# A change to a kernel

A Trainium2 kernel in Tile for eight cores. Each change is traced through the code before it is run; then its result is given, and at the end why.

## The inputs

From the reference program:

~~~python
D_MODEL = 2048
BATCH = 1
SEQ = 256
DEPTH = 1
RET_HEADS = 4
RET_QK_DIM = 64
RET_V_DIM = 128
RET_WIDTH = RET_HEADS * RET_V_DIM
RET_CHUNK = 128
RET_COLS = 2 * RET_HEADS * RET_QK_DIM + 2 * RET_WIDTH
RWKV_HEADS = 8
RWKV_HEAD_DIM = 64
RWKV_WIDTH = RWKV_HEADS * RWKV_HEAD_DIM
RWKV_DECAY_RANK = 96
RWKV_A_RANK = 96
RWKV_GATE_RANK = 256
RWKV_GN_EPS = 64e-5
RWKV_COLS = 3 * RWKV_WIDTH + RWKV_DECAY_RANK + RWKV_A_RANK + RWKV_GATE_RANK
MOBA_HEADS = 8
MOBA_HEAD_DIM = 128
MOBA_WIDTH = MOBA_HEADS * MOBA_HEAD_DIM
MOBA_BLOCK = 256
MOBA_TOPK = 3
MOBA_Q_CHUNK = 32
MOBA_COLS = 3 * MOBA_WIDTH
NEG_INF = -1e30
MIX_WIDTH = RET_WIDTH + RWKV_WIDTH + MOBA_WIDTH
IN_COLS = RET_COLS + RWKV_COLS + MOBA_COLS
D_FF = 5632
CONV_WIDTH = 3
NORM_EPS = 1e-6
kernel_name = "hybrid_retention_rwkv7_moba_convffn_trunk"
_drawn_inputs = setup_float32
def setup_float32(seed: int = 0) -> dict:
    key = jax.random.key(0)
    ks = jax.random.split(key, 24)
    D, L = D_MODEL, DEPTH
    f32 = jnp.float32
    def nrm(k, shape, scale):
        return jax.random.normal(k, shape, f32) * scale
    ratio = (jnp.arange(RWKV_WIDTH, dtype=f32) / (RWKV_WIDTH - 1)) ** 0.85
    return {
        "x": nrm(ks[0], (BATCH, SEQ, D), 1.0),
        "c": nrm(ks[1], (BATCH, D), 1.0),
        "w_in": nrm(ks[2], (L, D, IN_COLS), D ** -0.5),
        "w_out": nrm(ks[3], (L, MIX_WIDTH, D), MIX_WIDTH ** -0.5),
        "rwkv_mu": jax.random.uniform(ks[4], (L, RWKV_COLS), f32),
        "rwkv_w0": (-6.5 + 5.0 * ratio)[None, :] + nrm(ks[5], (L, RWKV_WIDTH), 0.1),
        "rwkv_w_up": nrm(ks[6], (L, RWKV_DECAY_RANK, RWKV_WIDTH), 0.1 * RWKV_DECAY_RANK ** -0.5),
        "rwkv_a0": nrm(ks[7], (L, RWKV_WIDTH), 0.1),
        "rwkv_a_up": nrm(ks[8], (L, RWKV_A_RANK, RWKV_WIDTH), RWKV_A_RANK ** -0.5),
        "rwkv_g_up": nrm(ks[9], (L, RWKV_GATE_RANK, RWKV_WIDTH), RWKV_GATE_RANK ** -0.5),
        "rwkv_k_k": 0.85 + nrm(ks[10], (L, RWKV_WIDTH), 0.05),
        "rwkv_k_a": 1.0 + nrm(ks[11], (L, RWKV_WIDTH), 0.05),
        "rwkv_r_k": -0.04 + nrm(ks[12], (L, RWKV_HEADS, RWKV_HEAD_DIM), 0.1),
        "rwkv_ln_w": 1.0 + nrm(ks[13], (L, RWKV_WIDTH), 0.05),
        "rwkv_ln_b": nrm(ks[14], (L, RWKV_WIDTH), 0.02),
        "w_ffn_up": nrm(ks[15], (L, D, 2 * D_FF), D ** -0.5),
        "ffn_conv_w": nrm(ks[16], (L, CONV_WIDTH, 2 * D_FF), CONV_WIDTH ** -0.5),
        "ffn_conv_b": nrm(ks[17], (L, 2 * D_FF), 0.02),
        "w_ffn_down": nrm(ks[18], (L, D_FF, D), D_FF ** -0.5),
        "w_ada": nrm(ks[19], (L, D, 6 * D), 0.5 * D ** -0.5),
        "b_ada": nrm(ks[20], (L, 6 * D), 0.02),
        "norm_mix": 1.0 + nrm(ks[21], (L, D), 0.05),
        "norm_ffn": 1.0 + nrm(ks[22], (L, D), 0.05),
        "norm_final": 1.0 + nrm(ks[23], (D,), 0.05),
    }
def setup_float32(seed=0):
    import zlib
    import numpy as np
    out = dict(_drawn_inputs(seed))
    spreads = {}
    factors = {'rwkv_w_up': 64.0,
     'rwkv_a0': 8.0,
     'rwkv_k_k': 200.0,
     'rwkv_k_a': 8.0,
     'rwkv_ln_w': 64.0,
     'rwkv_ln_b': 200.0,
     'ffn_conv_b': 27.508,
     'norm_mix': 3.893,
     'norm_ffn': 10.114}
    for name, (base, spread) in spreads.items():
        noise = np.random.default_rng([zlib.crc32(name.encode()), seed]).standard_normal(out[name].shape)
        drawn = base * np.exp(spread * noise) if base else spread * noise
        out[name] = __import__('jax').numpy.asarray(drawn.astype(out[name].dtype))
    for name, factor in factors.items():
        out[name] = (out[name] * factor).astype(out[name].dtype)
    return out
def setup_inputs():
    return {k: jnp.asarray(v).astype(jnp.bfloat16) for k, v in setup_float32(0).items()}
~~~

## The kernel

This version passes the check below. Parts that the changes do not touch are left out, as marked.

~~~python
import math
import numpy as np
import ml_dtypes
from concourse import bass, mybir
F32 = mybir.dt.float32
BF = mybir.dt.bfloat16
ALU = mybir.AluOpType
ACTF = mybir.ActivationFunctionType
AX = mybir.AxisListType
D = 2048
NK = 16
EPS = 1e-6
GN_EPS = 64e-5
DFF = 5632
FS = DFF // 8
RET_COLS = 1536
RW0 = RET_COLS
LR0 = RW0 + 1536
MO0 = RET_COLS + 1984
CW = math.exp(-0.5)
COL = (0, 128, 320, 448, 576)
TAIL = 256
def input_shard_spec():
    return {}
def _tables():
    i = np.arange(128)
    s, t = i[:, None], i[None, :]
    tri_i = (s <= t).astype(np.float64) - (s <= 63)
    tri_e = (s < t).astype(np.float64) - (s <= 63)
    mk = np.stack([i >= 64, i < 64], 1)
    shm = (t == s + 1).astype(np.float64) - (s == t)
# ... lines 32 to 37 stand in the diff
    lg = np.log1p(-np.exp2(-5.0 - h))
    dt_ = np.arange(256)[None, :] - i[:, None]
    ret = np.where(dt_ >= 0, np.exp(lg[:, None, None] * np.maximum(dt_, 0)), 0.0) * 64 ** -0.5
    sl = np.exp2(-8.0 * np.arange(1, 9) / 8)
    dd = 128 + i[:, None] - np.arange(256)[None, :]
    ali = np.where(dd >= 0, -sl[:, None, None] * dd, -1e30)
    return bf, lv, ret.astype(np.float32), ali.astype(np.float32)
def kernel(tc, ins, outs):
# ... lines 46 to 56 left out
    win = ins["w_in"][0]
# ... lines 58 to 61 left out
    with tc.sbuf_pool(name="sb", bufs=1) as P, tc.sbuf_pool(name="ar", bufs=1) as AR, tc.psum_pool(name="ps", bufs=1) as PS:
        _n = [0]
        def sb(shape, dt=BF, tag=None, bufs=None):
            _n[0] += 1
            nm = f"t{_n[0]}"
            kw = {} if bufs is None else {"bufs": bufs}
            return P.tile(shape, dt, name=nm, tag=tag or nm, **kw)
        def ar(shape, off, dt=BF, tag=None, bufs=1):
            _n[0] += 1
            return AR.tile(shape, dt, name=f"a{_n[0]}", tag=tag or f"a{_n[0]}", offset=off, bufs=bufs)
        def ps(tag, bufs, dt=F32):
            _n[0] += 1
            return PS.tile([128, 512 if dt == F32 else 1024], dt, name=f"p{_n[0]}", tag=tag, bufs=bufs)
        mm = lambda dt=F32: ps("mm", 3, dt)
        rw = lambda dt=F32: ps("rw", 3, dt)
        ms = lambda dt=F32: ps("ms", 2, dt)
        V, S, PE = nc.vector, nc.scalar, nc.tensor
        def rsqrt(dst, src):
            S.activation(dst, src, ACTF.Ln)
            S.activation(dst, dst, ACTF.Exp, scale=-0.5)
        kc = sb([128, 3], F32)
        for j, v in enumerate((1.0, EPS, GN_EPS)):
            V.memset(kc[:, j:j + 1], v)
        def sigmoid(dst, src, scale=-1.0):
            n = dst.shape[0]
            S.activation(dst, src, ACTF.Exp, scale=scale)
            S.activation(dst, dst, ACTF.Ln, bias=kc[0:n, 0:1])
            S.activation(dst, dst, ACTF.Exp, scale=-1.0)
        ab_mine = sb([128, 4], F32)
        ab_all = sb([128, 8, 4], F32)
# ... lines 92 to 98 stand in the diff
        rkvr = bigA[:, 0:3072].rearrange("p (r f) -> p r f", r=8)
        retr = bigA[:, 3072:7168].rearrange("p (r f) -> p r f", r=8)
        bigB = sb([128, 6144])
        hT_all = bigB[:, 0:4096].rearrange("p (r s f) -> p r s f", r=8, s=2)
        mo_mine = sb([128, 256])
        mo_all = sb([128, 8, 256])
# ... lines 105 to 107 left out
        wo_mine = sb([64, 256])
# ... lines 109 to 112 left out
        act_mine = [ar([128, 256], A2 + 20480 + 512 * j) for j in range(5)] + [ar([64, 256], A2 + 20480 + 2560)]
        act_all = [bigB[:, j * 2048:(j + 1) * 2048].rearrange("p (r f) -> p r f", r=8) for j in range(3)] + [mo_all[:], ro_[:], wo_[:, 4:8]]
# ... lines 115 to 120 left out
        lrp = ar([56, 8, 256], A3)
        rkvp = ar([128, 8, 2, 3, 64], A3 + 4096)
        retp = ar([128, 8, 2, 4, 64], A3 + 10240)
# ... lines 124 to 127 left out
        def ld(dst, src, gate=None, depth=3):
            d = nc.sync.dma_start(out=dst, in_=src)
            if gate is not None:
                after(d, gate)
            if depth and len(recent) >= depth:
                after(d, recent[-depth])
            recent.append(d)
            return d
        gq = nc.gpsimd
        aq = nc.scalar
        sends = [lr_all, bigA, bigB, mo_all, ro_, wo_, sq_all, ss_all, rss_all]
        NSEM = 23
        with tc.collective(replica_groups=G, shared_outs=[t[:] for t in sends], sems=NSEM) as cc, tc.manual_schedule():
            _s = [0]
            def gather(dst, src, pat, a2a=False):
                sem = cc.sems[_s[0]]
                _s[0] += 1
                kw = {"rearrange": pat} if a2a else {"repeat": pat}
                if "j" in pat:
                    kw["sizes"] = {"j": 4}
                inc = cc.remote_dma_broadcast_einops(dst, src, remote_sem=sem, **kw)
                cc.wait_inc(sem, inc, acquire=[dst])
            S.preload_act_table_set("natural_log_exp_and_others")
            xs = sb([128, 2, 256])
# ... lines 152 to 162 stand in the diff
                    src = wada[:, ds(pid * 256 + off, 256)].rearrange("(p k) c -> p k c", p=128)
                    ld(ada1[:, kq * 4:(kq + 1) * 4, j, :], src[:, kq * 4:(kq + 1) * 4, :], depth=0)
            adaload(0)
            adaload(1)
            pc8 = ar([8, 256], A0 + 23296)
# ... lines 168 to 171 left out
            for a in range(2):
                last = S.activation(junk[:, a, :], xs[:, a, :], ACTF.Square, accum_out=ss_mine[:, a:a + 1])
            gather(ss_all[:], ss_mine[:], "R p f -> S p R f")
            g0 = last
            for kq in (2, 3):
                for j, off in enumerate((0, 2048)):
                    src = wada[:, ds(pid * 256 + off, 256)].rearrange("(p k) c -> p k c", p=128)
                    ld(ada1[:, kq * 4:(kq + 1) * 4, j, :], src[:, kq * 4:(kq + 1) * 4, :], gate=g0, depth=0)
            w_in = ar([128, 2, 3520], A1)
            w_mo = ar([128, NK, 3, 128], A1 + 14080)
            def mload(q, h, gate=None, depth=3):
                src = win[:, ds(pid * 128 + MO0 + q * 1024, 128)].rearrange("(k p) c -> p k c", p=128)
                ld(w_mo[:, h * 8:h * 8 + 8, q, :], src[:, h * 8:h * 8 + 8], gate=gate, depth=depth)
            wsrc = win[ds(pid * 256, 256), :].rearrange("(s p) c -> p s c", p=128)
            def wload(c0, n, gate=None):
                return ld(w_in[:, :, c0:c0 + n], wsrc[:, :, c0:c0 + n], gate=gate, depth=0)
            wload(LR0, 448)
            for q in range(3):
                wload(RW0 + q * 512, 512)
            for q in range(3):
                wload(q * 512, 512)
            ada2 = ar([128, 16, 3, 256], A2)
            ada_src = lambda off: wada[:, ds(pid * 256 + off, 256)].rearrange("(p k) c -> p k c", p=128)
            def ada2load(j, h, gate=None, depth=3):
                ld(ada2[:, h * 8:h * 8 + 8, j, :], ada_src((4096, 6144, 8192)[j])[:, h * 8:h * 8 + 8, :], gate=gate, depth=depth)
# ... lines 197 to 204 left out
            mu_lr = sb([56, 1])
# ... lines 206 to 226 left out
            prow2 = sb([1, 512])
            cvr = ar([4, 2, FS], A3 + 26624)
            cth = sb([128, 16], F32)
            sigmoid(cth[:], c_sb[:])
            ca = sb([128, 16])
            V.tensor_mul(ca[:], cth[:], c_sb[:])
            pw = ms()
            for i_ in range(16):
                PE.matmul(pw[:], lhsT=IDN, rhs=cb[:, 0:512], start=True, stop=True)
            colp = sb([128, 2, 8], F32)
            p = ms(BF)
            for s_ in range(2):
                PE.transpose(p[:, s_ * 8:s_ * 8 + 8], pc8[:, s_ * 128:(s_ + 1) * 128], IDN[0:8, 0:8])
            V.tensor_copy(colp[:].rearrange("p s j -> p (s j)"), p[:, 0:16])
            bcol = lambda j: colp[:, :, j]
            ONB = sb([1, 128])
            V.memset(ONB[:], 1.0)
            pm1 = ms()
            def mod1(ks):
                for k in ks:
                    for j in range(4):
                        PE.matmul(pm1[:, j:j + 1], lhsT=ada1[:, k, j // 2, (j % 2) * 128:(j % 2) * 128 + 128],
                                  rhs=ca[:, k:k + 1], start=(k == 0 and j == 0), stop=(k == NK - 1 and j == 3), skip_group_check=True)
# ... lines 250 to 252 left out
            S.activation(rstd[:], rstd[:], ACTF.Ln, scale=1.0 / D, bias=kc[:, 1:2])
            S.activation(rstd[:], rstd[:], ACTF.Exp, scale=-0.5)
# ... lines 255 to 257 left out
            px = mm(BF)
            for s_ in range(2):
                for a in range(2):
                    PE.transpose(px[:, s_ * 256 + a * 128:s_ * 256 + a * 128 + 128], xn[:, a, s_ * 128:(s_ + 1) * 128], IDN)
            def warm(n):
                pw = mm()
                for i_ in range(n):
                    PE.matmul(pw[:], lhsT=IDN, rhs=cb[:, 0:512], start=True, stop=True)
            warm(1)
# ... lines 267 to 272 stand in the diff
            V.scalar_tensor_tensor(A1c[:], m1[:, 2:4], 1.0, bcol(6), op0=ALU.add, op1=ALU.mult)
# ... lines 274 to 279 stand in the diff
                return V.tensor_copy(dst, src) if _e[0] % 2 else S.copy(dst, src)
            def proj(out, lhs, rhs):
                for s_ in range(2):
                    PE.matmul(out, lhsT=lhs(s_), rhs=rhs(s_), start=(s_ == 0), stop=(s_ == 1))
            def reduce8(out, src, idn=IDN, rs=range(8)):
                for R in rs:
                    PE.matmul(out, lhsT=idn, rhs=src[:, R, :], start=(R == 0), stop=(R == 7))
            tok = lambda a: (lambda s_: hT[:, s_, a * 128:(a + 1) * 128])
            for S2 in range(4):
                p = mm()
                for h in range(2):
# ... lines 291 to 309 stand in the diff
            def ret_part(a, g_, ev):
                p = mm()
                proj(p[:], tok(a), lambda s_: w_in[:, s_, g_ * 512:g_ * 512 + 512])
                if g_ == 0:
                    for q in range(2):
                        dst = retp[:, :, a, q, :].rearrange("p (h j) c -> p h j c", j=2)
                        src = p[:, q * 256:(q + 1) * 256].rearrange("p (h c) -> p h c", h=4).unsqueeze(2).to_broadcast([128, 4, 2, 64])
                        ev(dst, src)
                else:
                    _g["re"] = ev(retp[:, :, a, 1 + g_, :], p[:].rearrange("p (r c) -> p r c", r=8))
            _g = {}
            def f_prb():
                for lo, hi in ((0, 512), (512, 640)):
# ... lines 323 to 330 stand in the diff
                for f in later:
                    f()
                later.clear()
                for f in fs_:
                    f()
# ... lines 336 to 338 left out
            def f_mq(q, c):
                if c == 0:
                    W["q"] = mm()
                for k in range(c * 4, c * 4 + 4):
                    PE.matmul(W["q"][:, 0:256], lhsT=w_mo[:, k, q, :], rhs=hk(k), start=(k == 0), stop=(k == 15))
                if c == 3:
                    w_ = W["q"]
                    S.copy(qkT[:, q, :], w_[:, 0:256])
            def f_mv(a, c):
                if c == 0 and a == 0:
                    W["v"] = mm()
                for k in range(c * 8, c * 8 + 8):
                    PE.matmul(W["v"][:, a * 128:(a + 1) * 128], lhsT=hk(k)[:, a * 128:(a + 1) * 128], rhs=w_mo[:, k, 2, :], start=(k == 0), stop=(k == 15))
                if c and a:
                    S.copy(mv_[:].rearrange("p a c -> p (a c)"), W["v"][:, 0:256])
            g2w = ar([128, 16, 256], A1 + 16384)
            wo_m = ar([128, 8, 256], A1)
# ... lines 356 to 361 stand in the diff
                ld(wo_w[:], wout_d[512:1024, ds(pid * 256, 256)].rearrange("(p j) c -> p j c", j=4))
                ups = lambda h: wup_d[:, ds(pid * FS + h * DFF, FS)].rearrange("(k p) c -> p k c", p=128)
# ... lines 364 to 374 stand in the diff
            def f_conv():
                p = ms(BF)
                for g in range(12):
                    h, c0 = (g // 5, COL[g % 5]) if g < 10 else (g - 10, TAIL)
                    o = p[:, g * 4:g * 4 + 4] if g < 10 else p[(g - 10) * 64:(g - 9) * 64, 40:44]
                    PE.transpose(o, cvr[:, h, c0:c0 + (128 if g < 10 else 64)], IDN[0:4, 0:4])
# ... lines 381 to 387 stand in the diff
            rqT = sb([64, 2, 256])
            rP0, rP1 = sb([128, 256]), sb([128, 128])
            rth = sb([128, 2, 64], F32)
            ro = sb([128, 2, 64], F32)
            rs = sb([128, 2], F32)
            rob = sb([128, 2, 64])
            rg, rv = rqg[:, :, 192:256], rqg[:, :, 128:192]
            def f_ret0(q):
                if q == 0:
                    W["p"] = mm()
                reduce8(W["p"][:], retr, rs=range(2 * q, 2 * q + 2))
                if q == 3:
                    S.copy(rqg[:].rearrange("p a c -> p (a c)"), W["p"][:])
            def f_ret2():
                p = mm(BF)
                for a in range(2):
                    for q in range(2):
                        PE.transpose(p[0:64, (q * 2 + a) * 128:(q * 2 + a + 1) * 128], rqg[:, a, q * 64:(q + 1) * 64], IDN)
                S.copy(rqT[:].rearrange("p q t -> p (q t)"), p[0:64, 0:512])
                S.activation(rth[:], rg, ACTF.Exp, scale=-1.0)
            def f_ret2b():
                S.activation(rth[:], rth[:], ACTF.Ln, bias=kc[:, 0:1])
                S.activation(rth[:], rth[:], ACTF.Exp, scale=-1.0)
            def f_ret3():
                p = mm()
# ... lines 413 to 416 left out
                gq.tensor_tensor(rth[:], rth[:], rg, op=ALU.mult)
            def f_ret4():
                p = mm()
# ... lines 420 to 424 left out
                def ev():
                    for a in range(2):
                        jk = sb([128, 64], F32, tag="rjk", bufs=2)
                        S.activation(jk[:], p[:, a * 64:(a + 1) * 64], ACTF.Square, accum_out=rss_mine[:, a:a + 1])
                    gather(rss_all[:], rss_mine[:], "R p f -> S p R f")
                    V.tensor_tensor(ro[:], p[:, 0:128].rearrange("p (a c) -> p a c", a=2), rth[:], op=ALU.mult)
# ... lines 431 to 463 left out
            def f_mo4():
                p = mm(BF)
                PE.transpose(p[:, 0:128], Pm[:, 0, 0:128], IDN)
                PE.transpose(p[:, 128:256], Pm[:, 1, 0:128], IDN)
                PE.transpose(p[:, 256:384], Pm[:, 1, 128:256], IDN)
                S.copy(PmT[:], p[:, 0:384])
            def f_mo5():
                p = mm()
                PE.matmul(p[:, 0:256], lhsT=mv_[:, 0, :], rhs=PmT[:, 0:256], start=True, stop=False, skip_group_check=True)
                PE.matmul(p[:, 128:256], lhsT=mv_[:, 1, :], rhs=PmT[:, 256:384], start=False, stop=True, skip_group_check=True)
                S.copy(mo_mine[:], p[:, 0:256])
                gather(mo_all[:], mo_mine[:], "R p f -> S p R f")
# ... lines 476 to 478 left out
            def f_mod2(j, s_):
                if s_ == 0:
                    W["m2"] = ms()
                p = W["m2"]
                for k in range(NK):
                    PE.matmul(p[:, s_:s_ + 1], lhsT=ada2[:, k, j, s_ * 128:(s_ + 1) * 128], rhs=ca[:, k:k + 1],
                              start=(k == 0), stop=(k == NK - 1))
                if s_ == 0:
                    return
                V.tensor_tensor(m2[:, j, :], p[:, 0:2], bcol(2 + j), op=ALU.add)
                if j == 2:
                    V.scalar_tensor_tensor(A2m[:], SC2, 1.0, bcol(7), op0=ALU.add, op1=ALU.mult)
                    V.tensor_tensor(GA[:], G1, A2m[:], op=ALU.mult)
                    for t_ in range(2):
                        gq.tensor_scalar(xA[:, t_, :], xsT[:, t_, :], A2m[:, t_:t_ + 1], None, op0=ALU.mult)
                        V.tensor_copy(x1_mine[:, t_, 256:257], SH2[:, t_:t_ + 1])
                        V.memset(x1_mine[:, t_, 257:258], 0.0)
            xsT = ar([128, 2, 256], A3 + 24576, F32)
            xA = ar([128, 2, 256], A2 + 8192, F32)
            GA = sb([128, 2], F32)
            def f_xsT():
                p = mm(BF)
                for s_ in range(2):
                    for a in range(2):
                        PE.transpose(p[:, s_ * 256 + a * 128:s_ * 256 + a * 128 + 128], xs[:, a, s_ * 128:(s_ + 1) * 128], IDN)
# ... lines 504 to 513 stand in the diff
            def late_loads(gate):
                mload(1, 1, gate, 0)
                mload(2, 0)
                mload(2, 1)
                nc.sync.dma_start(out=prow2[:, 0:256], in_=ins["b_ada"][0][ds(pid * 256 + 10240, 256)].unsqueeze(0))
                nc.sync.dma_start(out=prow2[:, 256:512], in_=ins["norm_final"][ds(pid * 256, 256)].unsqueeze(0))
# ... lines 520 to 524 left out
            def f_rp(a, g_, ev):
                ret_part(a, g_, ev)
                if a and g_ == 2:
                    gather(retr, retp[:].rearrange("p r a q c -> p r (a q c)"), "R p S f -> S p R f", a2a=True)
                    late_loads(_g["re"])
            vc, sc_ = V.tensor_copy, S.copy
            L = lambda f, *a: (lambda: f(*a))
            mod2 = lambda j: [L(f_mod2, j, 0), L(f_mod2, j, 1)]
            sched = [
                [L(f_rp, 0, 0, vc), L(f_rp, 0, 1, sc_)],
                [L(f_rp, 0, 2, vc), L(f_rp, 1, 0, sc_)],
                [L(f_rp, 1, 1, vc), L(f_rp, 1, 2, sc_)],
                [L(f_mq, 0, c) for c in range(3)],
                [L(f_mq, 0, 3), L(f_mq, 1, 0), L(f_mq, 1, 1)],
                [L(f_ret0, 0), L(f_ret0, 1)],
                [L(f_ret0, 2), L(f_ret0, 3)],
                [f_ret2],
                [f_ret2b, L(f_mq, 1, 2)],
                [L(f_mq, 1, 3), f_ret3],
                [L(f_mo3, 0), L(f_mo3, 1), f_ret4],
                [L(f_mv, 0, 0), L(f_mo3b, 0)],
                [L(f_mv, 0, 1), L(f_mo3b, 1)],
# ... lines 547 to 561 stand in the diff
                V.scalar_tensor_tensor(lx[:, 1:256], plr[0:56, 0:255], mu_lrf[:], lx[:, 1:256], op0=ALU.mult, op1=ALU.add)
                sigmoid(lt[:], lx[:], lrc[:, 1:2])
                gq.tensor_scalar(lx[:], lx[:], lrc[:, 2:3], lrc[:, 3:4], op0=ALU.mult, op1=ALU.add)
                yield 2
# ... lines 566 to 572 stand in the diff
                p = rw()
# ... lines 574 to 591 stand in the diff
                sigmoid(sg[:, :, 0:64], puv[:, :, 0:64])
                sigmoid(sg[:, :, 64:128], puv[:, :, 64:128])
                gt = ar([128, 2, 64], A3 + 1024, F32)
                S.copy(gt[:], puv[:, :, 128:192])
                bc = lambda t: t.unsqueeze(1).to_broadcast([128, 2, 64])
                _t = [A3 + 3072]
# ... lines 598 to 602 left out
                V.tensor_tensor(kkr[:], k_, bc(kk_r), op=ALU.mult)
# ... lines 604 to 609 left out
                V.tensor_tensor(sgl[:], sg[:, :, 0:64], sgh[:], op=ALU.subtract)
                rsqrt(kn[:], kn[:])
                yield 2
                pl = ms()
                for i_, (m_, o0) in enumerate(((TRI_E, 0), (TRI_I, 128))):
                    for t_ in (sgh, sgl):
                        PE.matmul(pl[:, o0:o0 + 128], lhsT=m_, rhs=t_[:], start=(t_ is sgh), stop=(t_ is sgl))
                for n_, (t_, a) in enumerate(((sgh, 0), (sgh, 1), (sgl, 0), (sgl, 1))):
                    PE.matmul(pl[0:64, 256:257], lhsT=t_[:, a, :], rhs=MK[:, a:a + 1], start=(n_ == 0), stop=(n_ == 3))
                E_pr, E_ng, E_ps = (ar([128, 2, 64], A3 + 1536 + 512 * i_, F32) for i_ in range(3))
                v2 = lambda ap: ap.rearrange("p (a c) -> p a c", a=2)
                S.activation(E_pr[:], v2(pl[:, 0:128]), ACTF.Exp, scale=-CW)
                S.activation(E_ng[:], v2(pl[:, 128:256]), ACTF.Exp, scale=CW)
                S.activation(E_ps[:], v2(pl[:, 128:256]), ACTF.Exp, scale=-CW)
                Fd = sb([64, 1], F32)
                S.activation(Fd[:], pl[0:64, 256:257], ACTF.Exp, scale=-CW)
                a_ = sg[:, :, 64:128]
                kk = t64()
                V.tensor_tensor(kk[:], kkr[:], kn[:].unsqueeze(2).to_broadcast([128, 2, 64]), op=ALU.mult)
# ... lines 629 to 801 left out
                S.copy(PT[:], p2[:, 0:128])
                yield 1
# ... lines 804 to 809 left out
                def outp(a):
                    py = pys[a]
                    PE.matmul(py[:, 0:64], lhsT=MrkT[:, a, :], rhs=v_[:, a, :], start=True, stop=False)
# ... lines 813 to 816 left out
                def norm(a):
# ... lines 818 to 820 left out
                    S.activation(yr[:, a:a + 1], ymv[:, a, 1:2], ACTF.Ln, bias=kc[:, 2:3])
                    S.activation(yr[:, a:a + 1], yr[:, a:a + 1], ACTF.Exp, scale=-0.5)
                    V.scalar_tensor_tensor(yn[:, a, :], py[:, 0:64], ymv[:, a, 0:1], lwg[:, a, :], op0=ALU.subtract, op1=ALU.mult)
                outp(0)
                norm(0)
                yield 1
                outp(1)
                norm(1)
                pw_ = ms(BF)
                for a in range(2):
                    V.scalar_tensor_tensor(yo[:, a, :], yn[:, a, :], yr[:, a:a + 1], bvg[:, a, :], op0=ALU.mult, op1=ALU.add)
                yield 1
                for a in range(2):
                    PE.transpose(pw_[0:64, a * 128:(a + 1) * 128], yo[:, a, :], IDN)
                V.tensor_copy(wo_mine[:], pw_[0:64, 0:256])
                gather(wo_all, wo_mine[:], "R (p j) f -> S (R p) j f")
                yield 100
            for _ in rwkv():
                run_slot(sched.pop(0))
            run_slot([])
            x1T = ar([128, 2, 256], A2 + 2048, F32)
            sqx = sb([128, 2, 256])
            ONC = sb([128, 1])
# ... lines 844 to 871 stand in the diff
                ld(w_dn[:, :, j, :], gate=gsq if j == 0 else None, src=wdn_d.rearrange("(r f) c -> f r c", f=FS)[COL[j]:COL[j] + 128, :, ds(pid * 256, 256)], depth=4)
# ... lines 873 to 880 stand in the diff
            def up_mm(lhs):
                p = mm()
                for i_, k in enumerate((*range(0, NK, 2), *range(1, NK, 2))):
                    PE.matmul(p[:, 0:257], lhsT=lhs(k), rhs=x1_all[:, k % 2, k // 2, 0:257], start=(i_ == 0), stop=(i_ == NK - 1))
                return p
            def conv_a(g, p):
                u = ar([128, 258], A2 + 18432, BF, tag="u", bufs=3)
                c2 = sb([128, 1], F32, tag="c2", bufs=3)
                t_ = ar([128, 256], A2 + 14336, F32, tag="cvt", bufs=4)
                V.tensor_tensor(u[:, 2:258], p[:, 0:256], rbc[:], op=ALU.mult)
                V.scalar_tensor_tensor(c2[:], p[:, 256:257], csum[:, g:g + 1], cw[:, g, 3:4], op0=ALU.mult, op1=ALU.add)
                S.activation(u[:, 0:2], p[:, 256:257].to_broadcast([128, 2]), ACTF.Copy, scale=-1.0)
                S.activation(t_[:], u[:, 2:258], ACTF.Identity, scale=cw[:, g, 2:3], bias=c2[:])
                return g, u, t_
            def conv_b(x):
                g, u, t_ = x
                V.scalar_tensor_tensor(t_[:], u[:, 1:257], cw[:, g, 1:2], t_[:], op0=ALU.mult, op1=ALU.add)
                V.scalar_tensor_tensor(t_[:], u[:, 0:256], cw[:, g, 0:1], t_[:], op0=ALU.mult, op1=ALU.add)
                return t_
            def glu_a(gg, n):
                th = ar([128, 256], A2 + 8192, F32, tag="th", bufs=2)
                S.activation(th[0:n, :], gg, ACTF.Silu)
                return th
            def glu_b(j, th, vv, n):
                V.tensor_tensor(act_mine[j][:], th[0:n, :], vv, op=ALU.mult)
                gather(act_all[j], act_mine[j][:], "R p f -> S p R f" if j < 5 else "R (p j) f -> S (R p) j f")
            def down(j, a, acc, first, last):
                wd = (lambda R: w_dn[:, R, j, :]) if j < 5 else (lambda R: w_dn5[:, R, :])
                n = 8 if j < 5 else 4
                for R in range(n):
                    PE.matmul(acc[:, 0:256], lhsT=act_all[j][:, R, a * 128:(a + 1) * 128], rhs=wd(R),
                              start=(first and R == 0), stop=(last and R == n - 1))
            folds = list(range(8))
            def fold():
                for R in (folds.pop(0), folds.pop(0)) if folds else ():
                    gq.tensor_tensor(w_dn[:, R, 4, :], w_dn[:, R, 4, :], g2r[:], op=ALU.mult)
            w_cols = lambda h, j: (lambda k: w_up[:, k, h, COL[j]:COL[j] + 128])
# ... lines 918 to 921 left out
            def up_pair(j):
# ... lines 923 to 933 left out
                pend.append(fin1)
                pend.append(lambda: glu_b(j, st["th"], st["tv"][:], 128))
            def up_tail():
# ... lines 937 to 939 left out
                def fin1():
                    st["t"] = conv_b(xt_)
                    st["g"] = ar([64, 256], A3 + 28672, F32)
                    S.activation(st["g"][:], st["t"][64:128, :], ACTF.Silu)
                pend.append(fin1)
                pend.append(lambda: glu_b(5, st["g"], st["t"][0:64, :], 64))
            for h in range(2):
                gq.tensor_copy(w_tail[:, :, h], w_up[:, :, h, TAIL:TAIL + 64])
            def norm2():
                p = ms()
                PE.matmul(p[:, 0:256], lhsT=ONES[:], rhs=sq_all[:], start=True, stop=True)
                S.activation(rbc[:], p[:, 0:256], ACTF.Ln, scale=1.0 / D, bias=kc[:, 1:2])
                S.activation(rbc[:], rbc[:], ACTF.Exp, scale=-0.5)
                S.preload_act_table_set("silu_and_others")
# ... lines 954 to 959 stand in the diff
                    for k in ks:
                        PE.matmul(p[:, 0:257], lhsT=lhs(k), rhs=x1_all[:, k % 2, k // 2, 0:257], start=(k == 0), stop=(k == NK - 1))
            queue = [p for p, _ in first]
            def up_inter(j):
                grp = [(mm(), w_cols(h, j)) for h in range(2)]
                for kq in range(0, NK, 4):
                    for p, lhs in grp:
                        for k in range(kq, kq + 4):
                            PE.matmul(p[:, 0:257], lhsT=lhs(k), rhs=x1_all[:, k % 2, k // 2, 0:257], start=(k == 0), stop=(k == NK - 1))
                return [p for p, _ in grp]
            _um = up_mm
# ... lines 971 to 976 stand in the diff
            up_pair(3)
# ... lines 978 to 984 stand in the diff
            up_pair(4)
            fold()
            fold()
            flush()
            ys = sb([128, 2], F32)
            fs = sb([128, 2], F32)
            of = ar([128, 2, 8, 256], A1)
            V.memset(y_mine[:, :, 257:258], 0.0)
            def finish(a):
                if a == 0:
                    S.preload_act_table_set("natural_log_exp_and_others")
                x2 = ar([128, 256], A2 + 10240, F32, tag="x2", bufs=2)
                V.tensor_tensor(x2[:], pd2[a][:, 0:256], acc[:, a, :], op=ALU.add)
                jk = ar([128, 256], A2 + 12288, F32, tag="fjk", bufs=2)
                S.activation(jk[:], x2[:], ACTF.Square, accum_out=ys[:, a:a + 1])
                V.tensor_tensor(y_mine[:, a, 0:256], x2[:], nfin[:], op=ALU.mult)
                S.copy(y_mine[:, a, 256:257], ys[:, a:a + 1])
                gather(y_all[:, a], y_mine[:, a], "R p f -> S p R f")
# ... lines 1003 to 1007 left out
            for a in range(2):
                down(3, a, pd[a], False, False)
                down(5, a, pd[a], False, True)
                V.tensor_tensor(acc[:, a, :], pd[a][:, 0:256], g2r[:], op=ALU.mult)
                V.tensor_tensor(acc[:, a, :], acc[:, a, :], x1k[:, a, :], op=ALU.add)
                pd2.append(mm())
# ... lines 1014 to 1017 left out
            for a in range(2):
                V.reduce_sum(fs[:, a:a + 1], y_all[:, a, :, 256:257], axis=AX.XY)
                S.activation(fs[:, a:a + 1], fs[:, a:a + 1], ACTF.Ln, scale=1.0 / D, bias=kc[:, 1:2])
                S.activation(fs[:, a:a + 1], fs[:, a:a + 1], ACTF.Exp, scale=-0.5)
                for r0, r1, r2 in ((0, 3, 4), (4, 6, 8)):
                    V.tensor_scalar(of[:, a, r0:r1], y_all[:, a, r0:r1, 0:256], fs[:, a:a + 1], None, op0=ALU.mult)
                    S.activation(of[:, a, r1:r2], y_all[:, a, r1:r2, 0:256], ACTF.Copy, scale=fs[:, a:a + 1])
                    nc.sync.dma_start(out=out[0, a * 128:(a + 1) * 128, r0 * 256:r2 * 256], in_=of[:, a, r0:r2].rearrange("p r c -> p (r c)"))
~~~

## The check

Each version is built for the chip and then run in the instruction-level simulator with its race detector on. The run must end, and the outputs must be finite and agree with the reference within bounds. A version can fail by a data race, a semaphore race, a deadlock, NaN or inf, wrong values, a read of memory that it has not written, or a refusal by the build. The simulator fills memory that was never written with NaN and refuses most reads of bytes that still belong to an earlier tile. Tile gives a tile its slot at its first write; tiles of one tag take their slots in the order in which the code first writes them, while other ready work may be reordered; a deadlock over slots is found when the kernel is built.

## Change 1, to the kernel above

~~~diff
--- before.py
+++ after.py
@@ -32,6 +32,11 @@
     cols = [np.eye(128), (s < t), (s <= t), shm, (s == 127) & (t == 0), tri_e, tri_i, mk]
     same = lambda n: s // n == t // n
     low = [(t < s) & same(4), same(16) & ~same(4) & (t < s), same(64) & ~same(16) & (t < s), ~same(64) & (t < s)]
+    sel = np.zeros((128, 4, 56))
+    for q in range(112):
+        for j in range(4):
+            sel[q, j, (q % 14) * 4 + j] = 1
+    cols.append(sel.reshape(128, 224))
     lv = np.concatenate([low[0], low[0].T] + low[1:], 1).astype(np.uint8)
     bf = np.concatenate([x.astype(np.float32) for x in cols], 1).astype(ml_dtypes.bfloat16)
     h = np.arange(4, dtype=np.float64)
@@ -92,7 +97,7 @@
         A0, A1, A2, A3 = 0, 45056, 71424, 96000
         wo_ = sb([128, 8, 256])
         wo_all = wo_[:, 0:4]
-        lrr = wo_[0:56]
+        lrr = wo_[0:112, 0:4]
         lr_mine = sb([56, 256])
         lr_all = sb([112, 4, 256])
         bigA = sb([128, 7168])
@@ -152,11 +157,12 @@
             nc.sync.dma_start(out=xs[:], in_=x_d[:, ds(pid * 256, 256)].rearrange("(a p) c -> p a c", p=128))
             c_sb = sb([128, 16])
             aq.dma_start(out=c_sb[:], in_=ins["c"][0].rearrange("(p k) -> p k", p=128))
-            cb = sb([128, 898])
+            cb = sb([128, 1122])
             aq.dma_start(out=cb[:], in_=d_bf[:, :])
             cbv = lambda j: cb[:, j * 128:(j + 1) * 128]
             IDN, SUT, IUT, SHM, E27, TRI_E, TRI_I = (cbv(j) for j in range(7))
             MK = cb[:, 896:898]
+            SEL = cb[0:112, 898:1122].rearrange("p (j c) -> p j c", j=4)
             ada1 = ar([128, 16, 2, 256], A0)
             def adaload(kq):
                 for j, off in enumerate((0, 2048)):
@@ -267,6 +273,7 @@
             mod1(range(8, 12))
             warm(1)
             mod1(range(12, 16))
+            warm(2)
             m1 = sb([128, 4], F32)
             V.tensor_tensor(m1[:].rearrange("p (j s) -> p j s", j=2), pm1[:, 0:4].rearrange("p (j s) -> p j s", j=2), colp[:, :, 0:2].rearrange("p s j -> p j s"), op=ALU.add)
             A1c = sb([128, 2], F32)
@@ -274,6 +281,10 @@
             hT = ar([128, 2, 256], A0 + 29696)
             V.tensor_scalar(hT[:, 0, :], px[:, 0:256], A1c[:, 0:1], m1[:, 0:1], op0=ALU.mult, op1=ALU.add)
             V.tensor_scalar(hT[:, 1, :], px[:, 256:512], A1c[:, 1:2], m1[:, 1:2], op0=ALU.mult, op1=ALU.add)
+            omu_lr = sb([56, 1], F32)
+            mu_lrf = sb([56, 1], F32)
+            V.tensor_scalar(omu_lr[:], mu_lr[:], -1.0, 1.0, op0=ALU.mult, op1=ALU.add)
+            V.tensor_copy(mu_lrf[:], mu_lr[:])
             _e = [0]
             def evac(dst, src):
                 _e[0] += 1
@@ -291,19 +302,17 @@
                     c0 = LR0 + (S2 * 2 + h) * 56
                     proj(p[0:56, h * 256:(h + 1) * 256], lambda s_: w_in[:, s_, c0:c0 + 56], lambda s_: hT[:, s_, :])
                 glr = evac(lrp[:, S2 * 2:S2 * 2 + 2, :].rearrange("p s f -> p (s f)"), p[0:56, :])
-            gather(lrr, lrp[:], "R p S f -> S p R f", a2a=True)
+            gather(lrr, lrp[:], "R (p j) S f -> S (R p) j f", a2a=True)
             gather(hT_all, hT[:], "R p s f -> S p R s f")
-            for a in range(2):
-                for q in range(3):
-                    p = mm()
-                    proj(p[:], tok(a), lambda s_: w_in[:, s_, RW0 + q * 512:RW0 + q * 512 + 512])
-                    grk = evac(rkvp[:, :, a, q, :], p[:].rearrange("p (r c) -> p r c", r=8))
-                    if (a, q) == (0, 1):
-                        mload(0, 0, grk, 0)
+            def rkv_part(a, q, ev):
+                p = mm()
+                proj(p[:], tok(a), lambda s_: w_in[:, s_, RW0 + q * 512:RW0 + q * 512 + 512])
+                return lambda: ev(rkvp[:, :, a, q, :], p[:].rearrange("p (r c) -> p r c", r=8))
+            for a, q in ((0, 0), (0, 1), (0, 2), (1, 0), (1, 1)):
+                rkv_part(a, q, evac)()
+            rkv_part(1, 2, evac)()
             gather(rkvr, rkvp[:].rearrange("p r a q c -> p r (a q c)"), "R p S f -> S p R f", a2a=True)
             prb = sb([128, 640])
-            omu_lr = sb([56, 1], F32)
-            mu_lrf = sb([56, 1], F32)
             prv = lambda j: prb[:, j * 64:(j + 1) * 64]
             kk_r, ka_r, rk_r, lnw_r, lnb_r = (prv(j) for j in range(2, 7))
             mu_b = prb[:, 448:640]
@@ -323,8 +332,6 @@
                     p = ms()
                     PE.matmul(p[:, 0:hi - lo], lhsT=ONB[:], rhs=prow[:, lo:hi], start=True, stop=True)
                     S.copy(prb[:, lo:hi], p[:, 0:hi - lo])
-            V.tensor_scalar(omu_lr[:], mu_lr[:], -1.0, 1.0, op0=ALU.mult, op1=ALU.add)
-            V.tensor_copy(mu_lrf[:], mu_lr[:])
             W = {}
             later = []
             def run_slot(fs_):
@@ -356,6 +363,7 @@
             wo_r = ar([128, 4, 256], A1 + 4096)
             wo_w = ar([128, 4, 256], A1 + 6144)
             w_up = ar([128, NK, 2, FS], A0)
+            upq = []
             def f_loads2():
                 ld(wo_m[:], wout_d[1024:2048, ds(pid * 256, 256)].rearrange("(r p) c -> p r c", p=128))
                 ld(wo_r[:], wout_d[0:512, ds(pid * 256, 256)].rearrange("(p j) c -> p j c", j=4))
@@ -364,11 +372,15 @@
                 def upl(c0, c1, nk):
                     for kq in range(0, NK, nk):
                         for h in range(2):
-                            ld(w_up[:, kq:kq + nk, h, c0:c1], ups(h)[:, kq:kq + nk, c0:c1])
-                for h in range(4):
+                            upq.append(lambda gate, kq=kq, h=h: ld(w_up[:, kq:kq + nk, h, c0:c1], ups(h)[:, kq:kq + nk, c0:c1], gate=gate))
+                upl(0, 320, 4)
+                for h in range(2, 4):
+                    upq.append(lambda gate, h=h: ld(g2w[:, h * 4:h * 4 + 4, :], ada_src(10240)[:, h * 4:h * 4 + 4, :]))
+                upl(320, 704, 4)
+                for f in upq[:6]:
+                    f(None)
+                for h in range(2):
                     ld(g2w[:, h * 4:h * 4 + 4, :], ada_src(10240)[:, h * 4:h * 4 + 4, :])
-                upl(0, 320, 4)
-                upl(320, 704, 4)
             cw = sb([128, 11, 4], F32)
             csum = sb([128, 11], F32)
             nfin = sb([128, 256])
@@ -381,7 +393,7 @@
                 V.tensor_copy(cw[:].rearrange("p g j -> p (g j)"), p[:, 0:44])
                 V.tensor_tensor(csum[:], cw[:, :, 0], cw[:, :, 1], op=ALU.add)
                 V.tensor_tensor(csum[:], csum[:], cw[:, :, 2], op=ALU.add)
-                p = mm()
+                p = ms()
                 PE.matmul(p[:, 0:256], lhsT=ONB[:], rhs=prow2[:, 256:512], start=True, stop=True)
                 S.copy(nfin[:], p[:, 0:256])
             rqg = sb([128, 2, 256])
@@ -504,10 +516,10 @@
                 S.copy(xsT[:].rearrange("p s t -> p (s t)"), p[:, 0:512])
             po = []
             def f_out(wt, at, n):
-                def f(s_, first=False):
+                def f(s_, first=False, rs=range(n)):
                     if first:
                         po.append(mm())
-                    for R in range(n):
+                    for R in rs:
                         PE.matmul(po[s_][:, 0:256], lhsT=wt[:, R, s_ * 128:(s_ + 1) * 128], rhs=at[:, R, :], start=(first and R == 0), stop=False)
                 return f
             fo_m, fo_r = f_out(wo_m, mo_all, 8), f_out(wo_r, ro_all, 4)
@@ -547,15 +559,16 @@
                 [L(f_mv, 1, 0), L(f_mo3c, 0), f_ret5],
                 [L(f_mv, 1, 1), L(f_mo3c, 1), f_ret6],
                 [f_ret7, f_mo4],
-                [f_mo5, f_xsT],
-                mod2(0),
-                [L(fo_r, 0, True), L(fo_r, 1, True)],
-                mod2(1) + mod2(2)[:1],
-                [L(fo_m, 0), L(fo_m, 1)] + mod2(2)[1:],
+                [f_mo5, L(f_mod2, 0, 0)],
+                [f_xsT, L(f_mod2, 0, 1)],
+                [L(fo_r, 0, True)] + mod2(1),
+                [L(fo_r, 1, True)] + mod2(2),
+                [L(fo_m, 0), L(fo_m, 1, False, range(4))],
             ]
             def rwkv():
                 plr = ms()
-                reduce8(plr[0:56, 0:256], lrr, IDN[0:56, 0:56])
+                for j in range(4):
+                    PE.matmul(plr[0:56, 0:256], lhsT=SEL[:, j, :], rhs=lrr[:, j, :], start=(j == 0), stop=(j == 3))
                 lx = ar([56, 256], A0 + 18432, F32)
                 lt = ar([56, 256], A0 + 19456, F32)
                 S.activation(lx[:], plr[0:56, 0:256], ACTF.Identity, scale=omu_lr[:])
@@ -566,7 +579,8 @@
                 f_prb()
                 lrg = V.scalar_tensor_tensor(lr_mine[:], lt[:], lrc[:, 0:1], lx[:], op0=ALU.mult, op1=ALU.add)
                 gather(lr_all[:], lr_mine[:], "R (p j) f -> S (R p) j f")
-                mload(0, 1, lrg, 0)
+                mload(0, 0, lrg, 0)
+                mload(0, 1, depth=0)
                 mload(1, 0, depth=0)
                 yield 2
                 rv2 = ar([128, 2, 192], A0 + 21248)
@@ -574,18 +588,18 @@
                 reduce8(p[:, 0:384], rkvr)
                 pv = p[:, 0:384].rearrange("p (a c) -> p a c", a=2)
                 V.tensor_tensor(rv2[:], pv, mu_b.unsqueeze(1).to_broadcast([128, 2, 192]), op=ALU.mult)
-                yield 2
-                PE.matmul(p[:, 0:384], lhsT=SHM, rhs=rv2[:].rearrange("p a c -> p (a c)"), start=False, stop=False, skip_group_check=True)
-                PE.matmul(p[:, 192:384], lhsT=E27, rhs=rv2[:, 0, :], start=False, stop=True, skip_group_check=True)
-                rkvh = sb([128, 2, 3, 64])
-                S.copy(rkvh[:].rearrange("p a q c -> p (a q c)"), p[:, 0:384])
-                r_, k_, v_ = (rkvh[:, :, q, :] for q in range(3))
                 pu = rw()
                 for a in range(2):
                     for R in range(4):
                         PE.matmul(pu[:, a * 192:(a + 1) * 192], lhsT=lr_all[:, R, a * 128:(a + 1) * 128], rhs=up[:, R, :],
                                   start=(R == 0), stop=False, skip_group_check=True)
                     PE.matmul(pu[:, a * 192:a * 192 + 128], lhsT=ONB[:], rhs=prow[:, 0:128], start=False, stop=True, skip_group_check=True)
+                PE.matmul(p[:, 0:384], lhsT=SHM, rhs=rv2[:].rearrange("p a c -> p (a c)"), start=False, stop=False, skip_group_check=True)
+                PE.matmul(p[:, 192:384], lhsT=E27, rhs=rv2[:, 0, :], start=False, stop=True, skip_group_check=True)
+                rkvh = sb([128, 2, 3, 64])
+                V.tensor_copy(rkvh[:].rearrange("p a q c -> p (a q c)"), p[:, 0:384])
+                yield 2
+                r_, k_, v_ = (rkvh[:, :, q, :] for q in range(3))
                 puv = pu[:, 0:384].rearrange("p (a c) -> p a c", a=2)
                 sg = ar([128, 2, 128], A3 + 0, F32)
                 sgh, sgl = sb([128, 2, 64]), sb([128, 2, 64])
@@ -844,28 +858,36 @@
             V.memset(ONC[:], 1.0)
             for s_ in range(2):
                 p = po[s_]
+                if s_:
+                    fo_m(1, False, range(4, 8))
                 for R in range(4):
                     PE.matmul(p[:, 0:256], lhsT=wo_w[:, R, s_ * 128:(s_ + 1) * 128], rhs=wo_all[:, R, :], start=False, stop=(R == 3))
                 gx1 = V.scalar_tensor_tensor(x1_mine[:, s_, 0:256], p[:, 0:256], GA[:, s_:s_ + 1], xA[:, s_, :], op0=ALU.mult, op1=ALU.add)
                 gather(x1_all[:, s_], x1_mine[:, s_], "R p f -> S p R f")
                 V.scalar_tensor_tensor(x1T[:, s_, :], p[:, 0:256], G1[:, s_:s_ + 1], xsT[:, s_, :], op0=ALU.mult, op1=ALU.add)
             g2r = ar([128, 256], A3 + 26624, F32)
-            pg2 = ms()
+            psq = ms()
+            def warm2(n):
+                pw = ms()
+                for i_ in range(n):
+                    PE.matmul(pw[:], lhsT=IDN, rhs=cb[:, 0:512], start=True, stop=True)
             def gain(ks):
+                pg2 = ms()
                 for k in ks:
-                    PE.matmul(pg2[:, 0:256], lhsT=ca[:, k:k + 1].to_broadcast([128, 128]), rhs=g2w[:, k, :], start=(k == 0), stop=False)
-            gain(range(0, 12))
-            psq = ms()
-            warm(1)
+                    PE.matmul(pg2[:, 0:256], lhsT=ca[:, k:k + 1].to_broadcast([128, 128]), rhs=g2w[:, k, :], start=(k == ks[0]), stop=(k == 7))
+                if ks[0]:
+                    PE.matmul(pg2[:, 0:256], lhsT=ONB[:], rhs=prow2[:, 0:256], start=False, stop=True)
+                    V.tensor_tensor(g2r[:], pg2[:, 0:256], g2r[:], op=ALU.add)
+                else:
+                    S.copy(g2r[:], pg2[:, 0:256])
+            gain(range(0, 8))
             for s_ in range(2):
                 gsq = S.activation(sqx[:, s_, :], x1T[:, s_, :], ACTF.Square)
                 PE.matmul(psq[0:1, 0:256], lhsT=ONC[:], rhs=sqx[:, s_, :], start=(s_ == 0), stop=(s_ == 1))
             V.tensor_copy(sq_mine[:], psq[0:1, 0:256])
             gather(sq_all[:], sq_mine[:], "R p f -> S (R p) f")
-            gain(range(12, 16))
-            PE.matmul(pg2[:, 0:256], lhsT=ONB[:], rhs=prow2[:, 0:256], start=False, stop=True)
-            S.copy(g2r[:], pg2[:, 0:256])
-            f_conv()
+            for i_, f in enumerate(upq[6:]):
+                f(gx1 if i_ == 0 else None)
             w_dn = ar([128, 8, 5, 256], A3)
             w_dn5 = ar([128, 4, 256], A3 + 20480)
             for j in (0, 4, 1, 2, 3):
@@ -873,8 +895,10 @@
             for R in range(8):
                 ld(w_dn5[R * 16:R * 16 + 16], wdn_d[R * FS + TAIL:R * FS + TAIL + 64, ds(pid * 256, 256)].rearrange("(p j) c -> p j c", j=4), depth=0)
             x1k = ar([128, 2, 256], A2 + 6144, F32)
-            IDF = ar([128, 128], A3 + 29696, F32)
-            V.tensor_copy(IDF[:], IDN)
+            xhl = ar([128, 2, 2, 256], A3 + 24576)
+            for s_ in range(2):
+                gq.tensor_copy(xhl[:, 0, s_, :], x1T[:, s_, :])
+                gq.tensor_tensor(xhl[:, 1, s_, :], x1T[:, s_, :], xhl[:, 0, s_, :], op=ALU.subtract)
             w_tail = ar([128, NK, 2, 64], A1 + 12288)
             rbc = ar([128, 256], A3 + 27648, F32)
             pd = [rw() for _ in range(2)]
@@ -954,6 +978,8 @@
             first = [(mm(), w_cols(h, j)) for h, j in ((0, 0), (1, 0), (0, 1))]
             order = [*range(0, 12, 2), *range(1, 12, 2), *range(12, 16)]
             for ks in (order[0:6], order[6:12], order[12:]):
+                if ks[0] == 1:
+                    f_conv()
                 for g_, (p, lhs) in enumerate(first):
                     if ks[0] == 1 and g_ == 1:
                         norm2()
@@ -971,6 +997,7 @@
             up_mm = lambda lhs: queue.pop(0) if queue else _um(lhs)
             up_pair(0)
             up_pair(1)
+            gain(range(8, 16))
             up_tail()
             queue += up_inter(2)
             up_pair(2)
@@ -978,7 +1005,8 @@
             for a in range(2):
                 p = ms()
                 for s_ in range(2):
-                    PE.transpose(p[:, s_ * 128:(s_ + 1) * 128], x1T[:, s_, a * 128:(a + 1) * 128], IDF[:])
+                    for t_ in range(2):
+                        PE.matmul(p[:, s_ * 128:(s_ + 1) * 128], lhsT=xhl[:, t_, s_, a * 128:(a + 1) * 128], rhs=IDN, start=(t_ == 0), stop=(t_ == 1))
                 V.tensor_copy(x1k[:, a, :], p[:, 0:256])
             fold()
             fold()
~~~

### Trace

1. The hunks, in order.
 - `sel` is appended to `cols`, so `d_bf` grows.
 - `lrr` becomes `wo_[0:112, 0:4]`.
 - `cb` grows to 1122 columns, and `SEL` is added.
 - `warm(2)` is added, tag `mm`.
 - `omu_lr` and `mu_lrf` move earlier.
 - The lr gather pattern changes. `rkv_part` replaces a loop, and `mload(0,0)` moves to `rwkv`.
 - `upq` splits the `w_up` and `g2w` loads.
 - The second PSUM tile of `f_conv` moves from `mm` to `ms`.
 - `f_out` gets `rs`, and the last five slots of `sched` are rearranged.
 - In `rwkv`, `pu` moves above a yield.
 - In the tail, `gain` is split, `f_conv` is moved, `xhl` replaces `IDF`, and the deferred loads are issued.

2. Does `SEL` sum the right rows? `cols` holds 7·128 = 896 columns, then `mk` 2, then 224, giving 1122. `lrp` is [56,8,256]. The pattern `R (p j) S f -> S (R p) j f` with j=4 gives p=14, so 8·14 = 112 destination partitions. Partition q=R·14+p at j holds row 4p+j, and `sel[q, j, (q % 14) * 4 + j] = 1` selects it. For q=0, j=0 that is row 0; for q=57 (p=1), j=2 it is row 6; for q=111, j=3 it is row 55. Four matmuls accumulate with start at j=0 and stop at j=3. The operands are `[112,56]` and `[112,256]`, both starting at partition 0. Correct.

3. Can a peer's `wo_all` send land on `lrr`, which shares its bytes, before it is read? A peer sends `wo_mine` only after its `pu` has read `lr_all`. That needs this core's `lr_mine`, which is computed from `plr` after `lrr` was read. The chain orders it.

4. `rkv_part` returns a lambda whose `p`, `a` and `q` are locals, and each is called at once. Five calls and then (1,2) cover all six pairs. `mload(0, 0, lrg, 0)` is written before the second yield. `f_mq(0, 0)` is in the fourth slot, so the load precedes its reader. Whether a left-out line names `grk` is not shown.

5. `pu` now precedes the SHM matmuls. It has its own `rw` tile and `p` has another, two of three slots. `p` keeps its sum in its own bank, so no start flag clears its bits. One yield leaves and one arrives, so the slot count holds. `lr_all` depends on no later slot of any core.

6. Slots: is every partial product issued exactly once? `fo_r(0, True)` appends `po[0]`, and the next slot appends `po[1]`. `fo_m(0)` does R 0..7. `fo_m(1)` does 0..3 in the slot, and the tail's `fo_m(1, False, range(4, 8))` does the rest before `wo_w`, whose R=3 stops. `f_xsT` still precedes `f_mod2(2, 1)`, a reader of `xsT`. `W["m2"]` now spans a yield for j=0, holding one of two `ms` slots. The rwkv lines there are left out.

7. Loads: `upq` has 8 + 2 + 8 = 18 entries. The first 6 are w_up kq 0, 4, 8 for both h. Then g2w quarters 0 and 1 load, i.e. k 0..7, which is what `gain(range(0, 8))` reads. Entry 6 is kq=12, h=0, gated on `gx1`. Entries 8 and 9 are g2w k 8..15, read by the later gain. Closures bind `kq` and `h` by default. Complete.

8. `gain`: the first call starts at k=0 and stops at 7. The second starts at 8 and stops on the ONB matmul, and V adds one PSUM operand to `g2r`. Is `g2r` complete before `fold` reads it? Eight entries in `folds`, two per call, need four calls; the printed lines show exactly four, all after `gain(range(8, 16))`. Closed.

9. `xhl`: A3+24576, 2·2·256·2 = 2048 bytes, over the bytes of `xsT`, whose last reader is the `x1T` instruction that `xhl` itself needs. hi + lo through IDN transposes to about 16 bits of mantissa. Starting the second s_ group clears bits, not data, as the Trainium skill's PSUM page states. All are SBUF operands for GpSimd. Sound.

10. `f_conv` moved: its PSUM tiles are `ms`, since the three `first` tiles fill `mm`. What of its SBUF source? `cvr = ar([4, 2, FS], A3 + 26624)` covers 2·704·2 = 2816 bytes, A3+26624 to 29440. `g2r = ar([128, 256], A3 + 26624, F32)` covers A3+26624 to 27648. They overlap. So the first write of `g2r` needs `cvr` released, and its printed readers are the transposes in `f_conv`.

11. Before the change, `S.copy(g2r[:], pg2[:, 0:256])` stood directly before `f_conv()`. ACT could wait there for the PE transposes, because every PE instruction up to them needed no later ACT work.

12. After the change, the `S.copy(g2r...)` sits inside `gain(range(0, 8))`. Then come, in order:
 - ACT: `gsq = S.activation(sqx...)`, twice.
 - PE: `psq` matmuls reading `sqx`.
 - PE: the first six k of the three `first` groups.
 - PE: the `cvr` transposes.
 If ACT keeps program order, the copy waits for the transposes, the Squares wait behind the copy, the `psq` matmuls wait for the Squares, and the transposes stand behind `psq` on PE. That is a cycle. The skill states that ScalarE is strict FIFO and that matmuls start in program order.

13. Could the scheduler put the Squares ahead of the copy? Then pg2 holds one `ms` slot, psq takes and frees the other, `f_conv` uses it, and `cvr` is released: no cycle. The block runs under `tc.manual_schedule()`, and the hand-made slots and warm-up matmuls suggest that written order is kept per engine. The printed lines do not settle it.

14. Weighing: arithmetic, indices and remote ordering close. The open fault is `g2r` over `cvr`, a wait cycle if engine order is as written, and otherwise harmless. The forecast is a deadlock over that slot, found at the build, with a pass as the alternative.

Verdict before the run: it deadlocks (chance of passing: 38 in 100).

### Result

The version deadlocked.

~~~text
concourse.bass_interp.DeadlockException: Deadlock detected!
Tile a237_1096 (needed by I-1107, InstTensorCopy from kernel.py::882) is waiting for a slot of tag 'a237' (without tag= or offset=, a tile's tag is its name) of pool 'ar' (bufs=1); live tiles on the bytes of that tag's free slots: a49_211.
If tiles on the same bytes must be live at the same time, give one of them other bytes, for example with offset= or a larger ring window.
Core 0, ins I-1108, InstActivation from kernel.py::885 deadlocked waiting for instruction I-1107, InstTensorCopy from kernel.py::882 to start in instruction I-1108
Core 0, ins I-1109, InstMatmult from kernel.py::886 deadlocked waiting for instruction I-1108, InstActivation from kernel.py::885 to complete in instruction I-1109
Core 0, ins I-1110, InstActivation from kernel.py::885 deadlocked waiting for instruction I-1108, InstActivation from kernel.py::885 to start in instruction I-1110
Core 0, ins I-1111, InstMatmult from kernel.py::886 deadlocked waiting for instruction I-1110, InstActivation from kernel.py::885 to complete in instruction I-1111
Core 0, ins I-1111, InstMatmult from kernel.py::886 deadlocked waiting for instruction I-1109, InstMatmult from kernel.py::886 to start in instruction I-1111
Core 0, ins I-1112, InstTensorCopy from kernel.py::887 deadlocked waiting for instruction I-1111, InstMatmult from kernel.py::886 to complete in instruction I-1112
Core 0, ins I-1113, InstRemoteDMABroadcastHostgenTriggerAnt from kernel.py::153 deadlocked waiting for instruction I-1112, InstTensorCopy from kernel.py::887 to complete in instruction I-1113
Core 0, ins I-1114, InstRemoteWaitInc from kernel.py::154 deadlocked waiting for instruction I-1113, InstRemoteDMABroadcastHostgenTriggerAnt from kernel.py::153 to complete in instruction I-1114
Core 0, ins I-1129, InstDMACopy from kernel.py::134 deadlocked waiting for instruction I-1110, InstActivation from kernel.py::885 to complete in instruction I-1129
[cut]
~~~

## Trying a fix

Steps 10 to 12 found this. a237 is `g2r`, a49 is `cvr`. I-1107 (882) is the copy in `gain(range(0, 8))`; I-1108 and I-1110 (885) are the Squares; I-1109 and I-1111 (886) are the `psq` matmuls. The message is cut. The patch puts `g2r`'s first write behind `f_conv`.

~~~diff
--- before.py
+++ after.py
@@ -879,7 +879,6 @@
                     PE.matmul(pg2[:, 0:256], lhsT=ONB[:], rhs=prow2[:, 0:256], start=False, stop=True)
                     V.tensor_tensor(g2r[:], pg2[:, 0:256], g2r[:], op=ALU.add)
-                else:
-                    S.copy(g2r[:], pg2[:, 0:256])
-            gain(range(0, 8))
+                return pg2
+            pg_lo = gain(range(0, 8))
             for s_ in range(2):
                 gsq = S.activation(sqx[:, s_, :], x1T[:, s_, :], ACTF.Square)
@@ -981,4 +980,5 @@
                 if ks[0] == 1:
                     f_conv()
+                    S.copy(g2r[:], pg_lo[:, 0:256])
                 for g_, (p, lhs) in enumerate(first):
                     if ks[0] == 1 and g_ == 1:
~~~

The Squares no longer queue behind the copy, so `psq` and the `cvr` transposes can run. The first half of the gain waits in one `ms` slot; `psq` and both tiles of `f_conv` use the other in turn, and the copy frees the first before `norm2`. The copy still precedes `gain(range(8, 16))`. The risk is a slot order that is not a free pool, or a fault in the left-out lines that the build had not yet reached. Chance of passing: 80 in 100.

The patched version was refused by the build.

~~~text
(TensorTensor: I-640)Source Kernel "test_kernel:timed_kernel"File "kernel.py",line 686 [INTERNAL_ERROR] [NCC_IBIR766] Instruction I-640 (TensorTensor) cannot run on engine Pool: the Pool engine does not support a mixed int/float TensorTensor (in0=bfloat16, in1=uint8). This is an instruction-specific engine requirement. Please check if the opcode is allowed to run on this engine with this exact instruction configuration. - Please open a support ticket at https:/issues/new. You may also be able to obtain more information using the 'XLA_IR_DEBUG' and 'XLA_HLO_DEBUG' environment variables.
~~~

### A second try, on top of the first

The first fault is gone; another that it hid now shows. The build refuses I-640, a Pool TensorTensor whose `in0` is bfloat16 and whose `in1` is uint8. The first patch lies behind line 686, and the hunk at -574 +588 shifts by 14, so 686 is line 672 of the kernel before, within the left-out 629 to 801 of `rwkv`. No printed hunk writes that line, so what brings it out is not shown. The uint8 operand is likely a mask from `lv`, and the call likely goes through `gq`. A repair can run that product on Vector, since the refusal is of Pool. Binding `gq` to `V` inside `rwkv`, from the `kk` line on, reaches it and leaves every Pool instruction outside that stretch alone.

~~~diff
--- before.py
+++ after.py
@@ -567,4 +567,5 @@
             ]
             def rwkv():
+                gq = nc.gpsimd
                 plr = ms()
                 for j in range(4):
@@ -639,4 +640,5 @@
                 S.activation(Fd[:], pl[0:64, 256:257], ACTF.Exp, scale=-CW)
                 a_ = sg[:, :, 64:128]
+                gq = V
                 kk = t64()
                 V.tensor_tensor(kk[:], kkr[:], kn[:].unsqueeze(2).to_broadcast([128, 2, 64]), op=ALU.mult)
~~~

The products of the left-out stretch of `rwkv` go to Vector, which the Pool refusal does not cover. Both engines compute in fp32, so the values should hold. The patch fails if the left-out line names `nc.gpsimd` itself, or if Vector, which keeps the written order, meets a slot wait that Pool did not. The deadlock repair has passed scheduling, but values and races are not yet judged. Chance of passing: 60 in 100.

The patched version passed the check.

The pass confirms that the deferred copy ends the cycle and that the refused product was issued through `gq` inside `rwkv`, a guess at left-out lines; that its mask comes from `lv` stays a guess. The patch cures both faults for the check and was not run on a chip. It gives up Pool for `gq` work in that stretch, beside Vector. Calling `f_conv()` ahead of `gain(range(0, 8))` is another place to mend.

## Why change 1 failed

The rule that decides the case is in the message: in this block under `tc.manual_schedule()` an instruction waits for its predecessor on the same engine "to start", so written order holds, and a tile needs its bytes free at its first write. Before the change the Squares and `psq` stood ahead of the copy, and `f_conv()` came directly after it.

The second fault follows another rule, given by the build: Pool does not support a TensorTensor that mixes integer and float inputs. Such a product belongs on Vector. The printed lines do not show why the kernel before the change was not refused for it.

On a chip. The build stops while the instructions are being ordered, so no program exists and nothing reaches a chip.

The trace in hindsight. Steps 10 and 12 decided it and hold: the byte ranges recount as given (2816 and 1024 bytes from A3+26624). Step 13's doubt, whether the Squares could go ahead of the copy, is settled by the words "to start" in the message; its ground, that hand-made slots "suggest that written order is kept", was a guess that the code's `tc.manual_schedule()` supported. Step 4 rested on left-out lines for `grk`, and step 6 for the `rwkv` lines around `W["m2"]`; the patched version keeps both parts of the change and passed. The mixed product on Pool stands in lines that the trace could not see.

To carry over. When a change under `tc.manual_schedule()` moves the last readers of a tile later, or the first write of a tile placed over any of its bytes earlier, list per engine what stands between the two, and check that nothing the readers need or queue behind needs that write or an instruction queued behind it.
